# A change to a kernel

A Trainium2 kernel in Tile. Each change is traced through the code before it is run; then its result is given, and at the end why.

## The inputs

From the reference program:

~~~python
D_MODEL = 1024
BATCH = 1
SEQ = 1024
DEPTH = 2
N_MIXERS = 2
CONV_WIDTH = 3
HEAD_DIM = 64
N_Q_HEADS = D_MODEL // HEAD_DIM
N_KV_HEADS = 4
GROUP = N_Q_HEADS // N_KV_HEADS
WINDOW = 128
BLOCK = 128
D_FF = ((8 * D_MODEL // 3 + 255) // 256) * 256
QKV_WIDTH = (N_Q_HEADS + 2 * N_KV_HEADS) * HEAD_DIM
N_CONV_LAYERS = (DEPTH + 1) // 2
N_ATTN_LAYERS = DEPTH // 2
EPS = 1e-6
kernel_name = "hybrid_shortconv_swa_sink_alibi_swiglu"
_drawn_inputs = setup_inputs
def setup_inputs(seed: int = 0) -> dict:
    key = jax.random.key(seed)
    ks = jax.random.split(key, 14)
    f32 = jnp.float32
    d = D_MODEL
    def w(k, shape, fan_in):
        return jax.random.normal(k, shape, f32) * (fan_in ** -0.5)
    return {
        "x": jax.random.normal(ks[0], (BATCH, SEQ, d), f32),
        "conv_w_in": w(ks[1], (N_CONV_LAYERS, d, 3 * d), d),
        "conv_w": w(ks[2], (N_CONV_LAYERS, CONV_WIDTH, d), CONV_WIDTH),
        "conv_w_out": w(ks[3], (N_CONV_LAYERS, d, d), d),
        "attn_w_qkv": w(ks[4], (N_ATTN_LAYERS, d, QKV_WIDTH), d),
        "attn_q_gain": 1.0 + 0.05 * jax.random.normal(ks[5], (N_ATTN_LAYERS, HEAD_DIM), f32),
        "attn_k_gain": 1.0 + 0.05 * jax.random.normal(ks[6], (N_ATTN_LAYERS, HEAD_DIM), f32),
        "attn_sinks": 0.5 * jax.random.normal(ks[7], (N_ATTN_LAYERS, N_Q_HEADS), f32),
        "attn_w_o": w(ks[8], (N_ATTN_LAYERS, N_Q_HEADS * HEAD_DIM, d), N_Q_HEADS * HEAD_DIM),
        "norm_mixer": 1.0 + 0.05 * jax.random.normal(ks[9], (DEPTH, d), f32),
        "norm_ffn": 1.0 + 0.05 * jax.random.normal(ks[10], (DEPTH, d), f32),
        "ffn_w_gate_up": w(ks[11], (DEPTH, d, 2 * D_FF), d),
        "ffn_w_down": w(ks[12], (DEPTH, D_FF, d), D_FF),
    }
def setup_inputs(seed=0):
    import zlib
    import numpy as np
    out = dict(_drawn_inputs(seed))
    spreads = {}
    factors = {'attn_q_gain': 6.288, 'attn_k_gain': 6.275, 'attn_sinks': 200.0}
    for name, (base, spread) in spreads.items():
        noise = np.random.default_rng([zlib.crc32(name.encode()), seed]).standard_normal(out[name].shape)
        drawn = base * np.exp(spread * noise) if base else spread * noise
        out[name] = __import__('jax').numpy.asarray(drawn.astype(out[name].dtype))
    for name, factor in factors.items():
        out[name] = (out[name] * factor).astype(out[name].dtype)
    return out
~~~

## The kernel

This version passes the check below. Parts that the changes do not touch are left out, as marked.

~~~python
import heapq
from collections import deque
from contextlib import ExitStack
from types import SimpleNamespace
import concourse.bass as bass
import concourse.tile as tile
from concourse import mybir
from concourse._compat import with_exitstack
F32 = mybir.dt.float32
F32R = mybir.dt.float32r
AF = mybir.ActivationFunctionType
ALU = mybir.AluOpType
P = 128
D = 1024
T = 1024
NK = D // P
NB = T // P
HD = 64
NH = 16
DFF = 2816
NF = DFF // P
NCONV = 3
EPS = 1e-6
MASKED = -1e30
NKV = 4
SLOPES = [2.0 ** (-8.0 * (h + 1) / NH) for h in range(NH)]
QUAD = NH // NKV
C_GAIN = 0
C_CONV = C_GAIN + 4 * NK
C_SINK = C_CONV + NCONV * NK
C_QG = C_SINK + NH
C_KG = C_QG + 1
C_ONES = C_KG + 1
C_ID = C_ONES + 1
# ... lines 35 to 41 stand in the diff
SUMS = {2: 3, 3: 0, 5: 2, 6: 1}
GROUP = 4
HALF = T // 2
RING = 8
PAIRS = NF // 2
SLOTS = (PAIRS + 1) // 2
MM = 0.2265
LEAD = 13.0
@with_exitstack
def trunk_kernel(ctx: ExitStack, tc: tile.TileContext, xT, small, table, w_in, w_out, w_kv, w_q, w_o, w_gu, w_dn, out):
    nc = tc.nc
    sb = ctx.enter_context(tc.tile_pool(name="sb", bufs=1))
    pm = ctx.enter_context(tc.tile_pool(name="pm", bufs=1, space=bass.MemoryType.PSUM))
    dve, act, pool, pe = nc.vector, nc.scalar, nc.gpsimd, nc.tensor
    uid = [0]
    acc_tags = deque(f"acc{i}" for i in range(4))
    def slot(tag, shape=(P, D), dtype=F32, bufs=1):
        uid[0] += 1
        return sb.tile(list(shape), dtype, tag=tag, name=f"{tag}_{uid[0]}", bufs=bufs)
    def pair_slot(tag):
        return slot(tag, (P, 2, D), F32R)
    ends = {}
    def open_ends():
        if "stack" in ends:
            ends["stack"].close()
        ends["stack"] = ExitStack()
        uid[0] += 1
        ends["pool"] = ends["stack"].enter_context(
            tc.tile_pool(name=f"pe{uid[0]}", bufs=1, space=bass.MemoryType.PSUM)
        )
        return ends["pool"]
    open_ends()
    ctx.callback(lambda: ends["stack"].close())
    def bank(tag):
        uid[0] += 1
        if tag == "acc":
            tag = acc_tags[0]
            acc_tags.rotate(-1)
        if tag in ("acc0", "acc1"):
            return ends["pool"].tile([P, 512], F32, tag=tag, name=f"{tag}_{uid[0]}", bufs=1)
        return pm.tile([P, 512], F32, tag=tag, name=f"{tag}_{uid[0]}", bufs=1)
    def plain(ap):
# ... lines 84 to 120 left out
    class Acc:
        def __init__(self, tags=("acc", "acc")):
            self.parts = [(bank(tags[h]), slice(h * 512, h * 512 + 512)) for h in range(len(tags))]
# ... lines 124 to 137 left out
    def product(ps, w, operands, n=None):
# ... lines 139 to 141 left out
    def product_by_halves(ps, w, operands, n, chunk):
        i = 0
        for k0 in range(0, n, chunk):
            for h in (0, 1):
                c = slice(h * 512, h * 512 + 512)
                if k0 == 0:
                    ps.parts.append((bank("acc"), c))
                for k in range(k0, k0 + chunk):
                    kc = slice(k * P, (k + 1) * P)
                    for j, (wp, xp) in enumerate(((w.hi, 0), (w.hi, 1), (w.lo, 0))):
# ... lines 152 to 167 left out
    cst = slot("cst", (P, C_ROOM))
    means = slot("means", (P, P), F32R)
    nc.scalar.dma_start(cst[:, :C_SINK], small[:, :C_SINK])
# ... lines 171 to 173 left out
        slot(tag, bufs=2)
    for tag in [f"G{k}" for k in range(12) if k != 2]:
        slot(tag)
    for tag in ("s0", "s1"):
        slot(tag, (P, HALF))
    X = [slot(f"X{k}") for k in range(NK)]
    slot("G2", (P, D + 16))
    ident = cst[:, C_ID : C_ID + P]
    ones = cst[:, C_ONES : C_ONES + 1]
    own = cst[:, C_OWN : C_OWN + P].bitcast(mybir.dt.int32)
    state = {}
    def finish_x(stage, m, first, hi_eng=act, ss_eng=pool, parts=1):
        g = cst[:, C_GAIN + stage * NK + m : C_GAIN + stage * NK + m + 1]
        if first:
            state["xs"] = {}
        xs = pair_slot(f"XS{m}")
        state["xs"][m] = xs
        cs = [slice(i * D // parts, (i + 1) * D // parts) for i in range(parts)]
        for c in cs:
            if hi_eng is act:
                act.activation(xs[:, 0, c], X[m][:, c], AF.Copy, scale=g)
            else:
                hi_eng.tensor_scalar(xs[:, 0, c], X[m][:, c], g, None, ALU.mult)
        for c in cs:
            dve.scalar_tensor_tensor(xs[:, 1, c], X[m][:, c], g, plain(xs[:, 0, c]), ALU.mult, ALU.subtract)
        if first:
            state["ss"] = slot("G1")
            act.activation(state["ss"], X[m], AF.Square)
        else:
            sq = slot(("G2", "G11")[m % 2])
            act.activation(sq, X[m], AF.Square)
            ss_eng.tensor_tensor(state["ss"], state["ss"], sq, ALU.add)
    def rsqrt(y, m, shape):
        t = slot("rs_t", shape, bufs=2)
        act.activation(t, m, AF.Ln)
        act.activation(y, t, AF.Exp, scale=-0.5)
        dve.tensor_tensor(t, y, y, ALU.mult)
        dve.tensor_tensor(t, t, m, ALU.mult)
        dve.tensor_scalar(t, t, -0.5, 1.5, ALU.mult, ALU.add)
        dve.tensor_tensor(y, y, t, ALU.mult)
    def token_r():
        r = slot("r", (P, NB))
        m = slot("rs_m", (P, NB))
        for h in range(2):
            c = slice(h * 4, h * 4 + 4)
            token_mean(h, m[:, c])
            rsqrt(r[:, c], m[:, c], (P, 4))
        state["mean"] = m
        return r
    def token_mean(h, m):
        ps = bank("P3")
        ss = state["ss", h]
        for b in range(4):
            pe.matmul(ps[:, b : b + 1], ss[:, b * P : (b + 1) * P], ones, start=True, stop=True)
        dve.tensor_scalar(m, ps[:, 0:4], 1.0 / D, EPS, ALU.mult, ALU.add)
# ... lines 229 to 235 stand in the diff
        return cst[:, C_HALF + i * NK + m : C_HALF + i * NK + m + 1]
    def rms_rows(ss, parts, mean, rows, square):
        v = {}
        def hi():
            v["x"] = parts()
            act.copy(v["x"][:, 0], ss())
        def lo():
            dve.tensor_tensor(v["x"][:, 1], ss(), plain(v["x"])[:, 0], ALU.subtract)
        def sums():
            v["m"] = mean()
            for e in (0, 1):
                pe.matmul(v["m"], means, v["x"][:, e], start=e == 0, stop=e == 1)
        def guess():
            y = v["y"] = rows()
            act.activation(y, v["m"], AF.Ln, bias=cst[:, C_EPS : C_EPS + 1])
            act.activation(y, y, AF.Exp, scale=-0.5)
            v["q"] = square()
            act.activation(v["q"], y, AF.Square)
        def newton():
            dve.scalar_tensor_tensor(v["q"], v["m"], EPS, v["q"], ALU.add, ALU.mult)
            dve.scalar_tensor_tensor(v["y"], v["q"], -3.0, v["y"], ALU.add, ALU.mult)
        return hi, lo, sums, guess, newton
    def add_x(m, ps):
        for src, c in ps.parts:
            dve.tensor_tensor(X[m][:, c], src, X[m][:, c], ALU.add)
    def residual_tile(src, operands, m):
        w = load_w(src, len(operands))
        ps = Acc()
        yield from product(ps, w, operands)
        add_x(m, ps)
    def issue_behind(op, other, reason):
        info = mybir.DependencyInfo(mybir.DependencyClass.NoSync, mybir.DependencyReason.DATA)
        tc.add_manual_dep(op.ins, other.ins.name, info, reason=reason)
    def conv_layer():
        xs = {}
        ps_b, ps_x, ps_c = Acc(), Acc(), Acc(SPARE)
        wb, wx, wc = Weights(), Weights(), Weights(("G8", "G6", "G7"))
        wc1 = Weights(("G9", "G10", "G8"))
        def load_b(k, n):
            wb.load_pairs(w_in[0], k, n)
        def load_parts(k, n):
            load_b(k, n)
            wx.load_pairs(w_in[2 * NK], k, n)
            wc.load_pairs(w_in[NK], k, n)
        def load_x(k, c=slice(0, D)):
            nc.sync.dma_start(X[k][:, c], xT[k * P : (k + 1) * P, c])
        act.preload_act_table_set("natural_log_exp_and_others")
        zero = slot("s1", (P, P), F32R)
        dve.memset(plain(zero), 0.0)
        ps = bank("P3")
        for _ in range(WARM):
            pe.matmul(ps, zero, zero.unsqueeze(1).to_broadcast([P, 4, P]), start=True, stop=True)
        load_x(0, slice(0, 512))
        load_b(0, 1)
        load_x(0, slice(512, D))
        wx.load_pairs(w_in[2 * NK], 0, 1)
        wc.load_pairs(w_in[NK], 0, 1)
        load_x(1)
        load_parts(1, 1)
        for k in range(NK):
            if 0 < k < NK - 1:
# ... lines 297 to 302 stand in the diff
                n = 1 if k < 2 else 2
                for w in (wb, wx, wc):
                    w.split(k, n, act, dve)
            finish_x(0, k, k == 0, hi_eng=dve if k < 2 else act, ss_eng=dve, parts=2 if k == 0 else 1)
            if k < NK - 2:
                for ps, w in ((ps_b, wb), (ps_x, wx), (ps_c, wc)):
                    run(product_step(ps, w, state["xs"][k], k, k == 0, False))
        xs = [state["xs"][k] for k in range(NK)]
        for k in range(0, NK, 2):
            wc1.load_pairs(w_in[NK + 1], k, 2)
        for k in range(0, NK, 2):
            wc1.split(k, 2, act, dve)
        line = Line()
        at = line.at
        line.end = -2 * 18 * MM
        for k in (NK - 2, NK - 1):
            for ps, w in ((ps_b, wb), (ps_x, wx), (ps_c, wc)):
                line.work(6, run, product_step(ps, w, xs[k], k, False, k == NK - 1))
# ... lines 321 to 341 stand in the diff
            line,
            {
                0: ("A0", "A1"),
                1: ("A2", "A3"),
                2: ("XS2", "XS3"),
                3: ("XS4", "XS5"),
                4: ("XS6", "XS7"),
                5: ("A4", "A5"),
                6: ("XS0", "XS1"),
            },
        )
        unit = 12 * MM
        halves = (lo_half, hi_half)
        plan_ = [("bx", 1), ("bx", 2), ("bx", 3), ("cc", 2), ("bx", 4), ("bx", 5), ("cc", 4), ("bx", 6), ("bx", 7), ("cc", 6)]
        n_units = len(plan_)
        def sources(u):
            kind, j = plan_[u]
            m1, m2 = (j, 2 * NK + j) if kind == "bx" else (NK + j, NK + j + 1)
            return w_in[m1], w_in[m2]
        in_sums = [tc.dram_tile((4, P, 4 * P), F32, name=f"s0_{u}") for u in range(GROUP)]
        for u in range(GROUP):
            it = {}
            at(-30.0 + u, load_pair, it, f"A{2 + u}", *sources(u))
            at((-9.0, -5.5, 3.5, 6.0)[u], sums_in_place, it, 0, 4)
            at((-6.4, -2.9, 6.1, 8.6)[u], store_sums, it, in_sums[u])
        kept = {name: tc.dram_tile((P, T), F32, name=f"in_{name}") for name in ("b0", "x0", "c0", "c1")}
        def keep(name, ps, tag, t):
            it = {}
            def copy(i):
                if not it:
                    it["x"] = slot(tag)
                act.copy(it["x"][:, halves[i]], ps.half(i))
            at(t, copy, 0)
            at(t + 0.05, copy, 1)
# ... lines 376 to 382 stand in the diff
            dve.tensor_tensor(out_(), a(), b(), ALU.subtract)
        def part(p, odd, h):
            return lambda: X[2 * p + odd][:, halves[h]]
        def t2(p):
            def get():
                if p // 2 not in T2:
                    T2[p // 2] = slot("WL", (P, 2, HALF), bufs=2)
                return T2[p // 2][:, p % 2]
            return get
        keep("b0", ps_b, "G4", -2.6)
        keep("x0", ps_x, "G5", -1.3)
        keep("c0", ps_c, "G11", 0.1)
        for p in range(4):
            t = -3.2 + 1.4 * p
            at(t, scale, 0, 2 * p)
            put(0, p, part(p, 0, 0), t + 0.7)
            t = 10.0 + 1.5 * p
            at(t, scale, 0, 2 * p + 1)
            put(1, p, part(p, 1, 0), t + 0.7)
            t = 18.5 + 1.7 * p
            at(t, scale, 1, 2 * p + 1)
            put(6, p, part(p, 1, 1), t + 0.7)
            t = 27.0 + 3.4 * p
            at(t, scale, 1, 2 * p)
            at(t + 0.7, t_sum, part(p, 0, 0), part(p, 0, 1), part(p, 0, 0))
            put(5, p, part(p, 0, 0), t + 1.4)
            t = 39.2 + 2.6 * p
            at(t, t_sum, t2(p), part(p, 1, 1), part(p, 0, 0))
            put(2, p, t2(p), t + 1.2)
            t = 49.0 + 2.6 * p
            at(t, t_sum, part(p, 0, 1), part(p, 1, 1), part(p, 0, 1))
            put(3, p, part(p, 0, 1), t + 0.7)
            t = 60.0 + 2.6 * p
            at(t, t_sum, part(p, 1, 0), part(p, 1, 0), t2(p))
            put(4, p, part(p, 1, 0), t + 0.7)
        ps_c1 = Acc()
        c1 = product(ps_c1, wc1, xs)
        for _ in range(3 * NK):
            line.work(2, next, c1)
        keep("c1", ps_c1, "G9", line.end + 0.05)
        Y = {}
        sa_tags = ["G11", "G10", "G8", "G9", "G11", "G8", "G9", "G8", "G9", "G8"]
        def taps(j, h, u_of, t):
            w = [cst[:, C_CONV + i * NK + j : C_CONV + i * NK + j + 1] for i in range(NCONV)]
            c = halves[h]
# ... lines 428 to 431 left out
            def add(s):
                a = max(c.start, s)
                y = Y[j][:, a : c.stop]
                dve.scalar_tensor_tensor(y, u_of()[:, a - s : c.stop - s], w[2 - s], y, ALU.mult, ALU.add)
            at(t, first)
            at(t + 0.8, add, 1)
            at(t + 0.85, add, 2)
        def gate(j, h, src):
            c = halves[h]
            dve.tensor_tensor(Y[j][:, c], src(), Y[j][:, c], ALU.mult)
        def unit_product(u, k, tag, direct):
# ... lines 443 to 460 left out
            def sa(i):
                return units[u, "sa"][:, halves[i]]
            def add(x):
                dve.tensor_tensor(x(), get(), x(), ALU.add)
            s3 = lambda: units[u, "s3"]
            flat = lambda: units[u, "sa"]
            def c22():
                dve.tensor_tensor(s3(), units[u, "b"], s3(), ALU.add)
# ... lines 469 to 473 left out
            if k == 1:
                at(t + 0.05, add, lambda: sa(0))
                if kind == "cc" and direct:
                    at(t + 0.8, gate, j, 0, lambda: sa(0))
            if k == 2:
                if direct:
                    at(t + 0.05, lambda: act.copy(sa(1), get()))
                else:
                    at(t + 0.05, add, lambda: sa(1))
            if k == 3 and direct:
                def f():
                    units[u, "s3"] = slot(f"s{u % 2}", (P, HALF))
# ... lines 486 to 490 left out
            if k == 3 and not direct:
                at(t + 0.05, add, s3)
                if kind == "bx":
                    at(t + 0.8, lambda: dve.tensor_tensor(sa(1), s3(), sa(1), ALU.mult))
            if k == 5 and not direct:
                def f():
                    if u in (2, 3):
                        units[u, "s3"] = X[2 * u - 2 - 2 * (u == 2)][:, lo_half]
                    else:
                        units[u, "s3"] = slot(f"s{u % 2}", (P, HALF))
                    act.copy(s3(), get())
                at(t + 0.05, f)
                at(t + 0.1, add, lambda: sa(1))
            if k == 6 and not direct:
                at(t + 0.05, lambda: act.copy(sa(1), get()))
            if k == 6 and direct:
                at(t + 0.05, add, lambda: sa(1))
# ... lines 508 to 512 left out
            if k == 4:
# ... lines 514 to 520 left out
                else:
                    c3 = lambda: X[6][:, lo_half]
# ... lines 523 to 528 left out
                unit_product(u, k, "acc" if k in (0, 2, 3, 4) else f"P{u % 2}", False)
        group_end = line.end
        def unit_weights(u, t):
            it = {}
            srcs = sources(u)
            def load1():
                units[u, "w1"] = slot("WR", (P, 2, 4 * P), bufs=2)
                nc.sync.dma_start(units[u, "w1"], srcs[0])
            def load2():
                units[u, "w2"] = slot("WH", (P, 2, 4 * P), bufs=2)
                nc.sync.dma_start(units[u, "w2"], srcs[1])
            def first():
                a, b = (slot("WL", (P, 2, 4 * P), bufs=2) for _ in range(2))
                units[u, "s", 2], units[u, "s", 3], units[u, "s", 5], units[u, "s", 6] = a[:, 0], a[:, 1], b[:, 0], b[:, 1]
                w1, w2 = units[u, "w1"], units[u, "w2"]
                it["f"] = sums_of(w1[:, 0], w1[:, 1], w2[:, 0], w2[:, 1], a[:, 0], a[:, 1], b[:, 0], b[:, 1])
                it["f"][0]()
            if u == GROUP:
                at(t - 9.7 * unit, load1)
                at(t - 9.3 * unit, load2)
            else:
                at(t - 11.7 * unit, load1)
                at(t - 9.4 * unit, load2)
            at(t - 6.0 * unit, first)
            for i, d in ((1, 5.8), (2, 5.45), (3, 5.2)):
                at(t - d * unit, lambda i=i: it["f"][i]())
        steady = lambda u, k: unit_product(u, k, {1: "P1", 5: "P0", 6: "P0"}.get(k, "acc"), True)
        steady(GROUP, 0)
        steady(GROUP, 1)
        for u in range(GROUP, n_units):
            unit_weights(u, line.end)
            if u + 1 == n_units:
                break
            for k in (2, 5, 3):
                steady(u, k)
            steady(u + 1, 0)
            steady(u, 4)
            steady(u, 6)
            steady(u + 1, 1)
        R = {}
        def back(name, tag, t):
            def load():
# ... lines 571 to 584 stand in the diff
        taps(0, 0, lambda: R["b0"], t + 53.0)
        taps(0, 1, lambda: R["b0"], t + 55.5)
        back("c1", "G11", t + 48.0)
        at(t + 58.5, gate_back, 1, "c1")
        back("c0", "G10", t + 60.0)
        at(t + 70.5, gate_back, 0, "c0")
        z = [None] * NK
        def split_z(j, tag, h, t):
            it = {}
            def hi():
                if z[j] is None:
                    z[j] = pair_slot(tag)
                it["steps"] = split_steps(z[j][:, 0, halves[h]], z[j][:, 1, halves[h]], Y[j][:, halves[h]])
                it["steps"][0]()
            at(t, hi)
            at(t + 0.7, lambda: it["steps"][1]())
        def load_again(m, t):
            def load():
                X[m] = slot(f"X{m}")
                load_x(m)
            at(t, load)
        def lead_in(part, item):
            u = n_units - 1
            s = line.end
            for k in (2, 5, 3):
                steady(u, k)
            part(0, 0, range(4))
            steady(u, 4)
            part(0, 1, range(4))
            steady(u, 6)
            tags = ("A0", "A1", "A2", "A3", "A4", "A5", "XS4", "XS5")
            e = line.end - s
            low = (-6.5, -5.5, 0.2, 1.2, 5.6, 6.6, 8.6, e - 2 * unit + 0.8)
            high = (-1.5, 8.0, 10.0, e - 1.0, e + 4.0, e + 9.0, e + 14.0, e + 19.0)
            again = (1.0, 10.0, 12.0, e + 3.5, e + 7.0, e + 12.0, e + 17.0, e + 22.0)
            for j in range(NK):
                split_z(j, tags[j], 0, s + low[j])
                split_z(j, tags[j], 1, s + high[j])
                load_again(j, s + again[j])
            return {(0, 0): 4, (0, 1): 4}
        mixer = channel_mixer(
# ... lines 626 to 633 left out
            slots=(
# ... lines 635 to 637 left out
                ("A0", "A1"),
# ... lines 639 to 649 left out
    hidden = [[tc.dram_tile((KINDS, 2, P, HALF), F32, name=f"h_{l}_{i}") for i in range(SLOTS)] for l in range(2)]
    lo_half, hi_half = slice(0, HALF), slice(HALF, T)
# ... lines 652 to 657 left out
        def at(self, t, f, *args):
            self.n += 1
            heapq.heappush(self.heap, (t, self.n, f, args))
# ... lines 661 to 672 left out
    def sums_of(a11, a12, a21, a22, s2, s3, s1, s4):
        return [
# ... lines 675 to 677 left out
            lambda: dve.tensor_tensor(s1, a21, a22, ALU.add),
        ]
    def weight_sums(dst, w1, w2, j0, n, raw_tag, sum_tag, line=None, t=0.0):
# ... lines 681 to 687 left out
        def add():
# ... lines 689 to 698 left out
        if line is None:
            load()
            add()
            store()
        else:
            line.at(t, load)
            line.at(t + (7.0 if sum_tag else 5.5), add)
            line.at(t + (9.5 if sum_tag else 7.5), store)
    def load_pair(it, tag, w1, w2):
        it["raw"] = slot(tag, (P, 2, 2, 4 * P))
        for i, w in enumerate((w1, w2)):
            nc.sync.dma_start(it["raw"][:, i], w)
    def sums_in_place(it, i=0, n=2):
        raw = it["raw"]
        a11, a12, a21, a22 = raw[:, 0, 0], raw[:, 0, 1], raw[:, 1, 0], raw[:, 1, 1]
        for o, a, b, op in (
            (a11, a11, a21, ALU.subtract),
            (a21, a21, a22, ALU.add),
# ... lines 717 to 727 left out
    def scheme(line, ring_tags):
        at = line.at
# ... lines 730 to 753 left out
        def split_granule(it, raw_of, n, room, t, lo_eng=dve):
            def hi():
                w, it["tag"] = room()
# ... lines 757 to 762 left out
        def granule_work(it, n, ops_of, j, bank_of, start, stop, cut=1):
            for e in range(n):
                last = stop and e == n - 1
                def three(e=e, last=last):
# ... lines 767 to 771 left out
                    for i in range(parts):
                        q = slice(i * HALF // parts, (i + 1) * HALF // parts)
# ... lines 774 to 777 left out
        def ring_granule(n, ops_of, j, bank_of, start, stop, src=None, raw_of=None, room=None, split=True, lo_eng=dve, cut=1):
# ... lines 779 to 783 left out
            if split:
                split_granule(it, raw_of, n, room or ring_room, t - LEAD, lo_eng)
            granule_work(it, n, ops_of, j, bank_of, start, stop, cut)
            if split and room is None:
                at(line.end, lambda: ring.append(it["tag"]))
            return it
        def bank_at(u, name, tag):
            def get():
                if (u, name) not in units:
                    units[u, name] = bank(tag)
# ... lines 794 to 806 left out
    def operands_of(line, slots):
        B = {k: [] for k in range(KINDS)}
        def put(k, p, src, t, lo_eng=dve):
            it = {}
            def hi():
                if not B[k]:
                    B[k] = [slot(tag, (P, 2, 2, HALF), F32R) for tag in slots[k]]
# ... lines 814 to 819 left out
    def channel_mixer(layer, next_stage, src_of, operands, raw_tags, extra_tags, slots, line, lead_in):
        at = line.at
# ... lines 822 to 828 left out
        def tail_weights(h, m, t):
# ... lines 830 to 838 left out
            def load_parts():
                tag = ("WR", "WH", "WL")[(NK * h + m) % 3]
                it["w"] = SimpleNamespace(hi=slot(tag, dtype=F32R, bufs=2), lo=slot(tag, dtype=F32R, bufs=2))
                for e, room in enumerate((it["w"].hi, it["w"].lo)):
                    nc.sync.dma_start(plain(room), wo_parts[m][e])
# ... lines 844 to 851 left out
        def tail_part(h, m, ks):
            c = slice(h * HALF, h * HALF + HALF)
            if (h, m) not in tails:
                tag = ("P0", "P2", "P1")[m % 3] if layer and h == 0 else "acc"
# ... lines 856 to 867 left out
        def tail_item(h, m, k0=0):
            c = slice(h * HALF, h * HALF + HALF)
            tail_part(h, m, range(k0, n_op))
            get = tails[h, m][1]
            later = state.pop("tail_at", None)
            t = later or line.end
            def square():
                if layer and h == 0 and m == 0:
                    units["sq"] = slot("A2", (P, 3, HALF))
                if m == 0:
                    state["ss", h] = units["sq"][:, 2] if layer and h == 0 else slot(f"s{h}", (P, HALF))
                    act.activation(state["ss", h], X[m][:, c], AF.Square)
                else:
                    if layer and h == 0:
                        units["sq", h, m] = units["sq"][:, m % 2]
                    else:
                        units["sq", h, m] = slot(f"G{10 + m % 2}", (P, HALF))
                    act.activation(units["sq", h, m], X[m][:, c], AF.Square)
            at(t + 0.05, lambda: dve.tensor_tensor(X[m][:, c], get(), X[m][:, c], ALU.add))
            at(t + 0.8, square)
            at(t + (2.6 if later else 0.9), lambda: nc.gpsimd.dma_start(xres[m][:, c], X[m][:, c]))
            if m:
                at(t + (4.3 if later else 1.6), lambda: dve.tensor_tensor(state["ss", h], state["ss", h], units["sq", h, m], ALU.add))
        B, put = operands_of(line, slots)
        def half_chain(h, t):
            def rows():
                units["rows", h] = bank("P2")
                return units["rows", h]
            steps = rms_rows(
                lambda: state["ss", h],
                lambda: slot("G10", (P, 2, HALF), F32R),
                lambda: bank("P3"),
                rows,
                lambda: slot("G11", (P, HALF)),
            )
            for d, f in zip((2.3, 2.9, 3.7, 3.75, 5.9), steps):
                at(t + d, f)
        def scale(h, m):
            c = slice(h * HALF, h * HALF + HALF)
            g = half_gain(layer, m)
            dve.scalar_tensor_tensor(X[m][:, c], X[m][:, c], g, units["rows", h], ALU.mult, ALU.mult)
# ... lines 909 to 949 left out
        for odd in (0, 1):
            if odd and whole:
                pace, t = 1.2, begin1 + 31.0
            for p in range(4):
                at(t, scale, 0, 2 * p + odd)
                put(odd, p, lambda p=p, odd=odd: X[2 * p + odd][:, lo_half], t + 0.8)
# ... lines 956 to 959 left out
        def t_lo(p):
            return X[2 * p][:, lo_half], X[2 * p][:, hi_half], X[2 * p + 1][:, lo_half], X[2 * p + 1][:, hi_half]
# ... lines 962 to 964 left out
        def sum_t2(p):
            if p % 2 == 0:
                T2[p // 2] = slot("WL", (P, 2, HALF), bufs=2)
# ... lines 968 to 983 left out
        for p in range(4):
            at(t, sum_t3, p)
            put(3, p, lambda p=p: X[2 * p][:, hi_half], t + 0.6)
            t += 2.4
        for p in range(4):
            put(5, p, lambda p=p: X[2 * p][:, lo_half], t - 0.8)
            t += 0.9
        for p in range(4):
            at(t, sum_t4, p)
            put(4, p, lambda p=p: X[2 * p + 1][:, lo_half], t + 0.6)
            t += 2.0
        for p in range(4):
            put(6, p, lambda p=p: X[2 * p + 1][:, hi_half], t - 0.8)
            t += 1.0
        H = {}
        def silu(x):
            state["silu"] = act.activation(x, x, AF.Silu)
        def unit_product(u, k, tag, direct):
# ... lines 1002 to 1026 left out
            if k == 0:
                def f():
                    units[u, "sa"] = slot(f"G{8 + u % 4}", (P, 2, HALF))
                    act.copy(sa(0), get())
                at(t + 0.05, f)
            if k == 1:
                at(t + 0.05, lambda: dve.tensor_tensor(sa(0), get(), sa(0), ALU.add))
# ... lines 1034 to 1036 left out
            def c22():
                dve.tensor_tensor(units[u, "s3"], units[u, "b"], units[u, "s3"], ALU.add)
            if k == 3:
                def f():
                    tag = f"s{u % 2}" if u not in (2, 3) else "X0" if u == 2 else "X2"
                    units[u, "s3"] = slot(tag, (P, HALF))
# ... lines 1043 to 1048 left out
            if k == 4:
                def f():
                    H[u] = slot(("X4", "X6", "X1", "X3")[u % 4])
                    dve.tensor_tensor(H[u][:, lo_half], get(), sa(0), ALU.mult)
                def g():
                    nc.gpsimd.dma_start(hidden[layer][u // 4][u % 2, u // 2 % 2], H[u][:, lo_half])
                at(t + 0.05, f)
                at(t + 0.8, g)
            if k == 6:
                at(t + 0.05, lambda: dve.tensor_tensor(sa(1), get(), sa(1), ALU.add))
                at(t + 0.8, lambda: silu(sa(1)))
                at(t + 1.6, lambda: dve.tensor_tensor(H[u][:, hi_half], units[u, "s3"], sa(1), ALU.mult))
                if u % 2:
# ... lines 1062 to 1064 left out
                    def f():
                        tt["a"], tt["b"] = slot("X5", (P, 2, HALF)), slot("X7", (P, 2, HALF))
                        he = H[u - 1]
                        dve.tensor_tensor(tt["b"][:, 1], he[:, hi_half], he[:, lo_half], ALU.subtract)
                        dve.tensor_tensor(tt["a"][:, 0], H[u][:, hi_half], tt["b"][:, 1], ALU.subtract)
                    def g():
                        dve.tensor_tensor(tt["a"][:, 1], H[u][:, hi_half], H[u - 1][:, hi_half], ALU.subtract)
                        dve.tensor_tensor(tt["b"][:, 0], H[u][:, lo_half], tt["a"][:, 0], ALU.subtract)
                    def stores():
                        nc.gpsimd.dma_start(dst[6, q], H[u][:, hi_half])
# ... lines 1075 to 1079 left out
        def bank_tag(u, k):
            if k == 1:
                return ("P0", "P1", "P3", "P0")[u]
# ... lines 1083 to 1111 left out
        def next_operand(m, h, t):
            c = slice(h * HALF, h * HALF + HALF)
            def hi():
                g = cst[:, C_GAIN + next_stage * NK + m : C_GAIN + next_stage * NK + m + 1]
# ... lines 1116 to 1118 left out
            def lo():
                g = cst[:, C_GAIN + next_stage * NK + m : C_GAIN + next_stage * NK + m + 1]
# ... lines 1121 to 1123 left out
        def down_product(u, k, granules):
# ... lines 1125 to 1139 left out
            c = slice(h * HALF, h * HALF + HALF)
            if cut > 1:
                for i, queue in enumerate((nc.sync, nc.scalar)):
                    q = slice(i * HALF // 2, (i + 1) * HALF // 2)
                    f = slice(c.start + q.start, c.start + q.stop)
                    at(t + 0.05, lambda q=q, f=f: dve.tensor_tensor(X[m][:, f], get()[:, q], X[m][:, f], ALU.add))
                    at(t + 0.05, lambda f=f, queue=queue: queue.dma_start(out[m * P : (m + 1) * P, f], X[m][:, f]))
                return
            at(t + 0.05, lambda: dve.tensor_tensor(X[m][:, c], get(), X[m][:, c], ALU.add))
# ... lines 1149 to 1156 left out
            def square():
                sq = slot(f"s{h}", (P, HALF)) if first else slot("WL", (P, HALF), bufs=2)
                act.activation(sq, X[m][:, c], AF.Square)
                if first:
                    state["ss", h] = sq
# ... lines 1162 to 1164 left out
            if not first:
                at(t + 1.6, lambda: dve.tensor_tensor(state["ss", h], state["ss", h], units["sq", k, u], ALU.add))
# ... lines 1167 to 1205 left out
        for i, (m, j, n) in enumerate(pieces):
# ... lines 1207 to 1216 left out
        staging = deque(["G10", "G11"])
        at(begin - 5 * unit, staging.append, "G8")
        at(begin + 8.5, staging.append, "G9")
        def load_hidden(k, i, t, t_split):
            n = min(2, PAIRS - 2 * i)
            it = {}
            def load():
                it["tag"] = staging.popleft()
                it["raw"] = slot(it["tag"], (P, 2, HALF))[:, 0:n]
                nc.sync.dma_start(it["raw"], hidden[layer][i][k, 0:n].rearrange("j p c -> p j c"))
            def hi():
                o = HB[k][i] = slot(slots2[k][i], (P, 2, 2, HALF), F32R)
# ... lines 1229 to 1236 left out
        for i, d in enumerate((7.6, 7.0, 4.7, 4.2, 3.2, 1.6)):
# ... lines 1238 to 1251 left out
        for k in range(1, KINDS):
            if k == KINDS - 1 and next_stage is not None:
                t = line.end
                for i, (m, h) in enumerate([(m, 0) for m in range(NK)] + [(m, 1) for m in range(1, NK, 2)]):
# ... lines 1256 to 1265 left out
    def attention_layer(line, mixer):
        at = line.at
# ... lines 1268 to 1272 left out
        def prepare():
            act.preload_act_table_set("natural_log_exp_and_others")
            sinks = cst[:, C_SINK : C_SINK + NH]
            dve.tensor_scalar(sinks, sinks, -1.0, None, ALU.mult)
            state["qkg"] = slot("qkg", (P, 1))
            dve.scalar_tensor_tensor(
                state["qkg"], cst[:, C_QG : C_QG + 1], -1.0 / HD**0.5, cst[:, C_KG : C_KG + 1], ALU.mult, ALU.mult
# ... lines 1280 to 1282 left out
        def token_r(h):
            c = slice(h * 4, h * 4 + 4)
            if h == 0:
                tok["r"], tok["m"], tok["eps"] = slot("r", (P, NB)), slot("rs_m", (P, NB)), slot("eps_r", (P, NB))
            token_mean(h, tok["m"][:, c])
            rsqrt(tok["r"][:, c], tok["m"][:, c], (P, 4))
            dve.tensor_scalar(tok["eps"][:, c], tok["m"][:, c], EPS, None, ALU.mult)
# ... lines 1290 to 1296 left out
        def split_kv(k):
            src = raw["kv", k // 2][:, k % 2]
            if k < 6:
                room = slot(("WR", "WH", "WL")[k // 2], (P, 2, 2 * NKV * HD), F32R, bufs=2)
            else:
                if k == 6:
                    raw["a2"] = slot("A2", (P, 2, 2, 2 * NKV * HD), F32R)
                room = raw["a2"][:, k - 6]
            WKV[k] = room
            return split_steps(room[:, 0], room[:, 1], src)
# ... lines 1307 to 1309 left out
        def split_q(k):
            if k < 4:
                room = slot(("A3", "A0", "A1", "A4")[k], (P, 2, D), F32R)
                WQ[k] = room[:, 0], room[:, 1]
# ... lines 1314 to 1325 left out
        for k, t in enumerate((-13.6, -12.4, -11.2, -10.0, 1.3, 2.7, -4.0, -3.2)):
            split_at(end0 + t, split_kv, k, 0.8)
        for k, t in enumerate((-14.5, -14.4, -11.9, -9.2, -7.2, -4.5, -1.8, 0.2)):
            at(end0 + t, load_q, k)
        for k, t in enumerate((-2.0, -0.9, 0.2, 1.9, 3.9, 5.2, 6.6, 8.2)):
            split_at(end0 + t, split_q, k, 1.2)
        room = {}
        def load_table():
            room["T"] = slot("A5", (P, NH, P))
            nc.sync.dma_start(room["T"], table.rearrange("p (h c) -> p h c", c=P))
# ... lines 1336 to 1347 left out
        def get_bank(d, key, tag):
            def get():
                if key not in d:
                    d[key] = bank(tag)
# ... lines 1352 to 1355 left out
        def q_tag(m):
            return f"P{m // 2 % 2}" if m % 2 else "P2"
        def q_piece(m, k):
            c = slice((m % 2) * HALF, (m % 2 + 1) * HALF)
            piece(get_bank(q_ps, m, q_tag(m)), m // 2, k, lambda: (WQ[k][0][:, c], WQ[k][1][:, c]))
        def mean_rows(d, b, n):
            d["m"] = slot("at_m", (P, 8), bufs=2)[:, 0:n]
            pool.tensor_scalar(d["m"], d["ss"], 1.0 / HD, tok["eps"][:, b : b + 1], ALU.mult, ALU.add)
        def guess_rows(d, b, n):
            d["y"] = slot("at_y", (P, 8), bufs=2)[:, 0:n]
            act.activation(d["y"], d["ss"], AF.Ln, scale=1.0 / HD, bias=tok["eps"][:, b : b + 1])
            act.activation(d["y"], d["y"], AF.Exp, scale=-0.5)
        def newton_rows(d, n):
# ... lines 1369 to 1371 left out
            pool.tensor_scalar(t, t, -0.5, 1.5, ALU.mult, ALU.add)
            pool.tensor_tensor(d["y"], d["y"], t, ALU.mult)
        KV = {}
        def side_room(i):
            if "side" not in room:
                room["side"] = slot("G11", (P, 2, QUAD * P))
            return room["side"][:, i]
        def k_room():
            return side_room(0)[:, 0 : NKV * HD].rearrange("p (g d) -> p g d", d=HD)
        def scratch():
            return side_room(0)[:, NKV * HD :].rearrange("p (g d) -> p g d", d=HD)
        def dv_room(b):
            if ("dv", b % 2) not in room:
                room["dv", b % 2] = slot(("G10", "G3")[b % 2], (P, 2, NKV, 2, HD), F32R)
            return room["dv", b % 2]
        def v_room(b):
            if "v" not in room:
                room["v"] = [slot(f"G{8 + i}", (P, 2, NKV, 2, HD), F32R) for i in (0, 1)]
            return room["v"][b % 4 // 2][:, b % 2]
# ... lines 1391 to 1403 left out
        def kv_sum(b):
            KV[b]["ss"] = slot("at_s", (P, 8), bufs=2)[:, 0:NKV]
            dve.tensor_reduce(KV[b]["ss"], KV[b]["sq"], mybir.AxisListType.X, ALU.add)
# ... lines 1407 to 1412 left out
        def kv_scale(b):
            y = KV[b]["y"].unsqueeze(2).to_broadcast([P, NKV, HD])
            dve.tensor_tensor(k_room(), kv_heads(b, 0), y, ALU.mult)
        def key_rooms(c):
            if "kz" not in room:
                room["kz"] = [slot(f"G{6 + i}", (P, 2, 2, 2, P), F32R) for i in (0, 1)]
            return room["kz"][c]
        KT = {}
        def key_turn(b, c):
            ps = KT[b, c] = bank(q_tag(2 * b + c) if b else ("P3", pv_tag)[c])
            pe.transpose(ps[:, 0:P], k_room()[:, 2 * c : 2 * c + 2].rearrange("p g d -> p (g d)"), ident)
        def key_hi(b, c):
            act.activation(key_rooms(c)[:, 1, 0, b % 2, :], KT[b, c][:, 0:P], AF.Copy, scale=state["qkg"])
        def key_lo(b, c):
            kz = key_rooms(c)[:, 1, :, b % 2, :]
            dve.scalar_tensor_tensor(kz[:, 1], KT[b, c][:, 0:P], state["qkg"], plain(kz)[:, 0], ALU.mult, ALU.subtract)
# ... lines 1429 to 1433 left out
        def whole_sum(b):
            v = plain(v_room(b + 1))
            pool.tensor_tensor(scratch(), v[:, :, 0, :], v[:, :, 1, :], ALU.add)
        def dv_sum(b):
            dve.scalar_tensor_tensor(
                scratch(), kv_heads(b, 1), tok["r"][:, b : b + 1], scratch(), ALU.mult, ALU.subtract
# ... lines 1440 to 1442 left out
        def dv_hi(b):
            d = dv_room(b)
            act.activation(d[0:HD, 0, :, 0, :], scratch()[0:HD], AF.Copy, scale=-1.0)
            act.copy(d[HD:P, 1, :, 0, :], scratch()[HD:P])
        def dv_lo(b):
            d = dv_room(b)
            dve.scalar_tensor_tensor(
                d[0:HD, 0, :, 1, :], scratch()[0:HD], -1.0, plain(d)[0:HD, 0, :, 0, :], ALU.mult, ALU.subtract
            )
            pool.tensor_tensor(d[HD:P, 1, :, 1, :], scratch()[HD:P], plain(d)[HD:P, 1, :, 0, :], ALU.subtract)
# ... lines 1453 to 1462 left out
        def q_sum(m):
            QC[m]["ss"] = slot("at_s", (P, 8), bufs=2)
            dve.tensor_reduce(QC[m]["ss"], QC[m]["x"], mybir.AxisListType.X, ALU.add)
# ... lines 1466 to 1471 left out
        def q_scale(m):
            QC[m]["q"] = slot("s0", (P, 8, HD))
            dve.tensor_tensor(QC[m]["q"], q_heads(m), QC[m]["y"].unsqueeze(2).to_broadcast([P, 8, HD]), ALU.mult)
        def q_turn(m):
            ps = QC[m]["ps"] = bank("P3")
            for i in range(QUAD):
                q = QC[m]["q"][:, 2 * i : 2 * i + 2].rearrange("p e d -> p (e d)")
                pe.transpose(ps[:, i * P : (i + 1) * P], q, ident)
        def q_hi(m, e):
            if e == 0:
                Q[m] = slot(f"G{4 + m % 2}", (P, 2, QUAD * P), F32R)
            rows = slice(e * HD, (e + 1) * HD)
            act.copy(Q[m][rows, e], QC[m]["ps"][rows])
        def q_lo(m, e):
            rows, rest = slice(e * HD, (e + 1) * HD), slice((1 - e) * HD, (2 - e) * HD)
            dve.tensor_tensor(Q[m][rest, e], QC[m]["ps"][rows], plain(Q[m])[rows, e], ALU.subtract)
        S = {}
        NU = 2 * 2 * NB
# ... lines 1490 to 1492 left out
        def e_room(u):
            if "E" not in room:
                room["E"] = slot("G2", (P, D + 16))[:, 0 : 2 * QUAD * (P + 1)].rearrange(
                    "p (i h c) -> p i h c", i=2, h=QUAD
                )
            return room["E"][:, u % 2]
# ... lines 1499 to 1518 left out
        def merge(u):
            o, p = logits(u)
            dve.copy_predicated(p, own.unsqueeze(1).to_broadcast([P, QUAD, P]), o)
        def bias(u):
# ... lines 1523 to 1525 left out
            dve.tensor_tensor(e_room(u)[:, :, 0:P], o if b == 0 else p, room["T"][:, h : h + QUAD, :], ALU.add)
        def sink(u):
            _, c, g = parts(u)
            h = C_SINK + 8 * c + QUAD * g
            pool.tensor_copy(e_room(u)[:, :, P], cst[:, h : h + QUAD])
# ... lines 1531 to 1545 left out
        def normal(u):
            e = e_room(u)[:, :, 0:P]
            pool.tensor_tensor(e, e, S[u]["den"].unsqueeze(2).to_broadcast([P, QUAD, P]), ALU.mult)
        def turn(u):
            ps = S[u]["pt"] = bank(pt_tag)
            e = e_room(u)
            for i in range(QUAD):
                pe.transpose(ps[:, i * P : (i + 1) * P], e[:, i, 0:P], ident)
        def turn_rooms():
            if "PT" not in room:
                room["PT"] = slot("G0", (P, 2, QUAD * P), F32R), slot("G1", (P, 2, QUAD, HD), F32R)
            return room["PT"]
# ... lines 1558 to 1564 left out
        def select(u, e):
            w, o = turn_rooms()
            w = by_halves(w[:, e])
            for i, (first, slope) in enumerate(((-1, 1), (0, -1))):
                rows, out = slice(i * HD, (i + 1) * HD), slice((i ^ e) * HD, ((i ^ e) + 1) * HD)
                pool.affine_select(o[out, i], w[rows, i], [[0, QUAD], [-slope, HD]], ALU.is_ge, 0.0, first, slope)
        def flat(x):
            return x.rearrange("p e d -> p (e d)")
        def values(u):
            b, c, g = parts(u)
            ps = S[u]["pv"] = bank(pv_tag)
# ... lines 1576 to 1588 left out
        def o_room(n):
            if n % 2 == 0:
                if "o" not in room:
                    room["o"] = slot("s1", (P, QUAD * P))
                return room["o"]
# ... lines 1594 to 1599 left out
        def o_add(u):
            o = o_rows(u)
            dve.tensor_tensor(o, S[u]["pv"][HD:P, :], o, ALU.add)
# ... lines 1603 to 1612 left out
        def lead_in(tail_part, tail_item):
# ... lines 1614 to 1683 left out
            def tail_piece():
# ... lines 1685 to 1687 left out
                else:
                    state["tail_at"] = state["next"]
# ... lines 1690 to 1692 left out
            def unit(u, last):
                s = line.end
                state["next"] = s + 11.2 if u + 1 < NU else None
# ... lines 1696 to 1724 left out
                if u < NU and g == 0:
                    kb = (b, 1) if c == 0 else (b + 1, 0)
                    if 0 < kb[0] < NB:
# ... lines 1728 to 1781 left out
                if b + 1 < NB and u % 4 == 2:
# ... lines 1783 to 1785 left out
                    if b + 2 < NB:
# ... lines 1787 to 1801 left out
        channel_mixer(
# ... lines 1803 to 1810 left out
            slots=(
                ("A0", "A1"),
# ... lines 1813 to 1833 left out
def _small(inp):
# ... lines 1835 to 1840 left out
    for s, g in enumerate(gains):
        c[:, C_GAIN + s * NK : C_GAIN + (s + 1) * NK] = cols(g)
# ... lines 1843 to 1874 left out
def kernel(**inputs):
# ... lines 1876 to 1884 left out
    args.append(nc.dram_tensor("out_0", (D, T), F32, kind="ExternalOutput").ap())
# ... lines 1886 to 1889 left out
~~~

## The check

Each version is built for the chip and then run in the instruction-level simulator with its race detector on. The run must end, and the outputs must be finite and agree with the reference within bounds. A version can fail by a data race, a semaphore race, a deadlock, NaN or inf, wrong values, a read of memory that it has not written, or a refusal by the build. The simulator fills memory that was never written with NaN and refuses most reads of bytes that still belong to an earlier tile. Tile gives a tile its slot at its first write; tiles of one tag take their slots in the order in which the code first writes them, while other ready work may be reordered; a deadlock over slots is found when the kernel is built. The race detector takes semaphore waits and drains, with what follows from them, as order. Queue order serves between TensorE's matmuls and transposes, except in the row-tile case below; on another engine it does not order a compute instruction's write after an earlier compute instruction's read, whatever the distance. It also counts as data races, when nothing orders them, two engines on one PSUM bank and 32-partition quadrant, reads included; two matmuls from different row tiles of one tiling mode into one bank and quadrant; and two Pool instructions in which different Q7 cores both read or both write the same 16 partitions, the cores being counted from each operand's start partition. A wait on an engine's compute instruction covers its earlier compute instructions. Most reads of SBUF or PSUM bytes last written under another tensor's name are refused, padding included.

## Change 1, to the kernel above

~~~diff
--- before.py
+++ after.py
@@ -35,7 +35,7 @@
 C_OWN = C_ID + P
 C_END = C_OWN + P
 C_HALF = C_END
-C_EPS = C_HALF + 2 * NK
+C_EPS = C_HALF + 3 * NK
 C_ROOM = 368
 WARM = 8
 KINDS = 7
@@ -229,7 +229,7 @@
     def rms_constants():
         dve.memset(plain(means), 1.0 / D)
         dve.memset(cst[:, C_EPS : C_EPS + 1], EPS)
-        for i, stage in enumerate((1, 3)):
+        for i, stage in enumerate((1, 3, 0)):
             g = cst[:, C_GAIN + stage * NK : C_GAIN + (stage + 1) * NK]
             dve.tensor_scalar(cst[:, C_HALF + i * NK : C_HALF + (i + 1) * NK], g, -0.5, None, ALU.mult)
     def half_gain(i, m):
@@ -297,6 +297,8 @@
                 load_x(k + 1)
                 if k % 2:
                     load_parts(k + 1, 2)
+            if k == 2:
+                rms_constants()
             if k == 4:
                 nc.sync.dma_start(cst[:, C_SINK:C_END], small[:, C_SINK:])
             if k < 2 or k % 2 == 0:
@@ -321,21 +323,41 @@
         rows = [None, None]
         r = {}
         def mean():
-            ps = bank("P3")
-            for b in range(NB):
+            ps = bank("P2")
+            for b in range(4):
                 pe.matmul(ps[:, b : b + 1], state["ss"][:, b * P : (b + 1) * P], ones, start=True, stop=True)
-            r["m"] = slot("rs_m", (P, NB))
-            r["r"] = slot("r", (P, NB))
-            dve.tensor_scalar(r["m"], ps[:, 0:NB], 1.0 / D, EPS, ALU.mult, ALU.add)
-            rsqrt(r["r"], r["m"], (P, NB))
+            r["m"] = slot("rs_m", (P, NB))[:, 0:4]
+            r["r"] = slot("r", (P, NB))[:, 0:4]
+            dve.tensor_scalar(r["m"], ps[:, 0:4], 1.0 / D, EPS, ALU.mult, ALU.add)
+            rsqrt(r["r"], r["m"], (P, 4))
         def turn():
-            for h in (0, 1):
-                rows[h] = bank(("P2", "P3")[h])
-                for b in range(4):
-                    row = r["r"][:, 4 * h + b : 4 * h + b + 1]
-                    pe.transpose(rows[h][:, b * P : (b + 1) * P], row.to_broadcast([P, P]), ident)
+            rows[0] = bank("P2")
+            for b in range(4):
+                row = r["r"][:, b : b + 1]
+                pe.transpose(rows[0][:, b * P : (b + 1) * P], row.to_broadcast([P, P]), ident)
+        def last_mean():
+            rows[1] = bank("P3")
+            return rows[1]
+        def scratch(name, tag):
+            def room():
+                r[name] = slot(tag)
+                return r[name][:, lo_half]
+            return room
+        rest = rms_rows(
+            lambda: state["ss"][:, hi_half],
+            lambda: slot("A0", (P, 2, HALF), F32R),
+            last_mean,
+            scratch("y", "G11"),
+            scratch("q", "G2"),
+        )
+        def last_rows():
+            y, q = r["y"][:, lo_half], r["q"][:, lo_half]
+            dve.scalar_tensor_tensor(q, rows[1], EPS, q, ALU.add, ALU.mult)
+            dve.scalar_tensor_tensor(rows[1], q, -3.0, y, ALU.add, ALU.mult)
         at(-7.6, mean)
         at(-5.0, turn)
+        for d, f in zip((-7.5, -5.6, -4.9, -4.8, 2.2), (*rest[:4], last_rows)):
+            at(d, f)
         tools = scheme(line, ["G0", "G3", "G6", "G7", "G1", "G2", "G4", "G5"])
         units, bank_at, ring_granule = tools.units, tools.bank_at, tools.ring_granule
         B, put = operands_of(
@@ -376,7 +398,7 @@
             at(t + 1.3, lambda: nc.sync.dma_start(kept[name], it["x"]))
         def scale(h, m):
             c = halves[h]
-            g = cst[:, C_GAIN + m : C_GAIN + m + 1]
+            g = half_gain(2, m) if h else cst[:, C_GAIN + m : C_GAIN + m + 1]
             dve.scalar_tensor_tensor(X[m][:, c], X[m][:, c], g, rows[h], ALU.mult, ALU.mult)
         T2 = {}
         def t_sum(out_, a, b):
@@ -571,14 +593,14 @@
                 R[name] = slot(tag)
                 nc.sync.dma_start(R[name], kept[name])
             def mult(h):
-                dve.tensor_tensor(R[name][:, halves[h]], R[name][:, halves[h]], rows[h], ALU.mult)
+                x = R[name][:, halves[h]]
+                dve.scalar_tensor_tensor(x, x, (1.0, -0.5)[h], rows[h], ALU.mult, ALU.mult)
             at(t, load)
             for h in (0, 1):
                 at(t + 8.0 + 0.7 * h, mult, h)
         def gate_back(j, name):
             dve.tensor_tensor(Y[j], R[name], Y[j], ALU.mult)
         t = group_end
-        at(t + 45.0, rms_constants)
         back("b0", "G10", t + 40.0)
         back("x0", "X0", t + 41.0)
         at(t + 50.0, lambda: dve.tensor_tensor(R["b0"], R["b0"], R["x0"], ALU.mult))
~~~

### Trace

1. Hunks in order.
 - `C_EPS` moves from `C_HALF + 16` to `C_HALF + 24`.
 - `rms_constants` adds stage 0, giving a third group of halved gains.
 - `rms_constants()` is called at k == 2 of the first loop. It writes `means` and the tail of `cst`.
 - `mean` uses bank P2 and four columns. `turn` fills only `rows[0]` in P2. `rows[1]` in P3 now comes from `rms_rows` on the upper half of `ss`, with scratch A0, G11 and G2, finished by `last_rows`.
 - `scale` takes `half_gain(2, m)` for h = 1.
 - `mult` becomes a `scalar_tensor_tensor` with 1.0 or -0.5, and the late `rms_constants` event is removed.

2. Columns of `cst`: C_CONV = 32, C_SINK = 56, C_QG = 72, C_KG = 73, C_ONES = 74, C_ID = 75, C_OWN = 203, C_END = C_HALF = 331. The third group is 347 to 354 and C_EPS = 355. C_ROOM = 368 covers it. `half_gain(2, m)` reads `331 + 16 + m`, which is the group written for i = 2, stage 0.

3. Early call. It reads `cst[:, C_GAIN ...]` for stages 1, 3 and 0, within columns 0 to 31, filled by `nc.scalar.dma_start(cst[:, :C_SINK], small[:, :C_SINK])` before the loop. The later DMA at k == 4 fills 56 to 330. Does it overwrite the halved gains? It stops at C_END = 331, so no byte is shared. `means` and column 355 are written before `sums` and `guess` use them, and Tile orders DVE against PE and ACT. The removed event had no other effect, since later layers read the same columns.

4. Algebra of the upper half. `guess` sets y = exp(-0.5 ln(m + eps)) and q = y². `last_rows` forms q = (m + eps)·q, then rows[1] = (q - 3)·y. The Newton result is -0.5·(q - 3)·y, so `rows[1]` is -2r. `scale(1, m)` multiplies by -0.5·gain, giving gain·r. `mult(1)` multiplies by -0.5, giving r. For h = 0 the row is r, with the plain gain and 1.0. Every printed reader of `rows` carries the factor. The body of `unit_product` is partly left out, but its operands come from `put` after `scale`.

5. Precision. `means` holds 1/1024, a power of two. `ss` enters as hi plus the remainder `ss() - plain(v["x"])[:, 0]`, in two accumulating matmuls with start on e = 0 and stop on e = 1. The table error of Ln and Exp is removed by the Newton step, in the form the mixer's own chain uses.

6. Operands. `rows[1]` is one [128, 512] fp32 bank. Ln reads PSUM on ACT with a [P, 1] bias. The first operation of `last_rows` has one PSUM input and SBUF q. The second has SBUF q and y and writes fp32 to PSUM, which the Trainium skill's PSUM page allows VectorE. `mult` has x in SBUF and rows in PSUM, one PSUM input. Starts are all at partition 0, so no quadrants differ.

7. P2. `mean` writes four columns, DVE reads them, and `turn` at -5.0 takes a new P2 tile. With one buffer it waits for the `tensor_scalar`, which needs nothing from `turn`. `r["r"]` has four written columns, and `turn` reads columns 0 to 3 only.

8. P3. The warm-up tile is finished. `last_mean` takes P3 at -4.9. Could ACT and DVE meet on that bank? q is written by Square after Ln and Exp, and `last_rows` needs q, so DVE follows ACT. Within one tile Tile also serialises two engines on a bank.

9. A0. The hi/lo tile is first written at -7.5 and last read by `sums` at -4.9. `put(0, 0, ...)` at -3.2 + 0.7 = -2.5 opens the A0 operand tile afterwards in code order. Its writers wait for `sums`, which does not wait for them.

10. G1 holds `ss`, now read until `lo` at -5.6. The ring is G0, G3, G6, G7, G1, G2 and so on, with splits at `t - LEAD`. If each tag holds one unit (4 tiles, hi and lo, 1024 columns) and units last 12·0.2265 = 2.718, even a unit start at 0 puts G1 at -13 + 10.9 = -2.1. The c1 product adds 24·2·0.2265 = 10.9 before the printed units. G1 therefore comes after `lo`.

11. G2. q is first written at -4.8 and last read at 2.2. The ring's G2 split comes at 0.6 at the earliest, about 11.5 with the c1 work. If it fell before 2.2 it would wait for `last_rows`, and `last_rows` needs only P3, q and y. The previous G2 tile is the square of m = 6, already added into `ss`.

12. G11. y is first written at -4.8, but `keep("c0", ps_c, "G11", 0.1)` opens the next G11 tile before `last_rows` at 2.2 in code. Is there a cycle? The c0 copy waits for `last_rows`, whose inputs are the P3 sums and G2 scratch. Only if `ps_c` occupied P3 would the sums wait for the c0 copy. `SPARE` stands in a left-out line. The P0 and P1 tags of the unit products leave room for it there, and the old code put both the mean and a row bank in P3 around -7.6 and -5.0. No printed line makes the cycle. `last_rows` can be scheduled ahead of the blocked copy as other ready work.

13. Scratch contents. `last_rows` reads `r["y"][:, lo_half]` and `r["q"][:, lo_half]`, the same tiles and all 512 columns that `guess` wrote. The names come from the same `slot` calls. `last_rows` at 2.2 precedes the first `scale(1, ...)` at 18.5. `hi_half` and `lo_half` are names of the outer function, already used through `halves`.

14. Space. No tag is added. A0's new tile is 4 KiB per partition against 8 KiB for its operand tile, and G2 and G11 get `(P, D)`, no larger than before.

15. Weighing. Values, constants, bank order and slot order all close on printed lines. The riskiest access is y in G11, overlapped in code by the c0 copy. It closes on `scratch("y", "G11")` being first written at -4.8 while its last reader depends on nothing from that copy, short of an unseen `SPARE` naming P3. The forecast is a pass.

Verdict before the run: it passes the check (chance of passing: 86 in 100).

### Result

The version deadlocked.

~~~text
DeadlockException: Deadlock detected!
Tile G11_103_550 (needed by I-551, InstTensorCopy from kernel.py::395) is waiting for a slot of tag 'G11' of pool 'sb' (bufs=1); all of that tag's slots are held by G11_94_500.
If the tiles on a line above must be live at the same time, raise bufs= for their tag or give some of them another tag.
  line 1908, in kernel: with tile.TileContext(nc) as tc:
~~~

## Trying a fix

The message names one wait: G11_103_550, first written by the copy I-551 of `keep`, needs the only G11 slot, held by G11_94_500. That holder is `y`, opened by `guess` at -4.8. `keep("c0", ps_c, "G11", 0.1)` opens the next G11 tile, yet the change records the last reader of `y`, `last_rows`, at 2.2. Step 12 saw this overlap and relied on reordering past the blocked copy. Between them, `put(0, 2, ...)` at 0.3 and `put(0, 3, ...)` at 1.7 record more split work; likely ACT work stands behind the copy, DVE remainders wait for it, and `last_rows` stands behind those. The repair records the last read before 0.1. All inputs of `last_rows` are recorded by -4.8, so -2.0 serves without a new tag or buffer. A0 and G2 are closed before reuse.

~~~diff
--- before.py
+++ after.py
@@ -357,5 +357,5 @@
         at(-7.6, mean)
         at(-5.0, turn)
-        for d, f in zip((-7.5, -5.6, -4.9, -4.8, 2.2), (*rest[:4], last_rows)):
+        for d, f in zip((-7.5, -5.6, -4.9, -4.8, -2.0), (*rest[:4], last_rows)):
             at(d, f)
         tools = scheme(line, ["G0", "G3", "G6", "G7", "G1", "G2", "G4", "G5"])
~~~

With `last_rows` at -2.0, the last accesses to `y` and the G2 scratch precede the c0 copy at 0.1 in code, so the G11 slot can be released without passing that copy. The values and the space total stay unchanged, and `scale(1, ...)` still follows. The remaining risk is a left-out line that holds P3 or G2 until later work, or a second fault hidden by this deadlock. Chance of passing: 83 in 100.

The patched version passed the check.

The pass confirms that issuing `last_rows` at -2.0 removes the deadlock. It does not confirm the leg through the `put` work, a guess that rests on left-out lines, and the patched version was not run on a chip. The patch cures the fault. It gives up the later place: `last_rows` now stands before `scale(0, 2)` at -1.8 in the code's order. Another scratch tag for y would be another place to mend, untested.

## Why change 1 failed

The cause comes from the message and the repair: on this tag with `bufs=1`, the last reader was issued after the next tile's first write, and the build did not move it forward, although no printed line makes its inputs need that write. No skill page is needed for it. Before the change the mean and the rows used `rs_m`, `r` and the banks P2 and P3, so no new temporary lay in G11 across the c0 copy at 0.1.

On a chip. The build stops while the instructions are being ordered, so no program exists and nothing reaches a chip.

The trace in hindsight. Step 12 went wrong. It found the exact place and asked whether there was a cycle, but looked only for one through data, with `ps_c` in P3. It closed with "`last_rows` can be scheduled ahead of the blocked copy as other ready work", which treats a permission to reorder as a promise. It never listed what ACT and DVE are given between 0.1 and 2.2, though the printed times showed the inversion on a tag with one slot.

Step 12 also argued that the P0 and P1 tags left room for `SPARE`, which no printed line shows. Step 15 rested safety on the first write of y and on what its last reader depends on, rather than on that reader's place in the order. Step 11 used the same reasoning for a G2 split before 2.2, that a wait for `last_rows` would be harmless because of its inputs. That does not follow either, and G2 rests on its split coming late. The patched version changes one issue time and leaves the rest of the change in place.

To carry over. When a change puts a new temporary into a `bufs=1` tag of a timed plan, compare the issue time of its last reader with that of the next tile's first write. If the reader comes later, the build passes only if the scheduler can move it forward, so issue it earlier or give the temporary another tag where the printed lines do not show that it can.
